# A change to a kernel

A Trainium2 kernel in raw Bass. Each change is traced through the code before it is run; then its result is given, and at the end why.

## The inputs

From the reference program:

~~~python
D_MODEL = 1024
BATCH = 1
SEQ = 1024
DEPTH = 2
DEC_BATCH = 8
DEC_SEQ = 8
PAST_LEN = 8192
PAGE_SIZE = 128
N_EVEN = (DEPTH + 1) // 2
N_ODD = DEPTH // 2
HG_HEADS = 4
HG_KDIM = 128
HG_VDIM = D_MODEL // 2 // HG_HEADS
HG_QDIM = HG_HEADS * HG_KDIM
HG_WIDTH = HG_HEADS * HG_VDIM
MLA_HEADS = 4
QK_NOPE = 128
QK_ROPE = 64
V_HEAD = 128
Q_LORA = 384
KV_LORA = 256
LAT_DIM = KV_LORA + QK_ROPE
MLA_WIDTH = MLA_HEADS * V_HEAD
MLA_SCALE = (QK_NOPE + QK_ROPE) ** -0.5
ROPE_THETA = 10000.0
Q_BLOCK = 128
NEG_BIG = -1e30
TINY = 1e-30
GLA_HEADS = 4
GLA_KEY = D_MODEL // 2
GLA_VAL = D_MODEL
GLA_HK = GLA_KEY // GLA_HEADS
GLA_HV = GLA_VAL // GLA_HEADS
GATE_RANK = 16
GATE_TAU = 16.0
D_FF = 4 * D_MODEL
CHUNK = 64
EPS = 1e-6
EVEN_SPLIT = [HG_QDIM, HG_QDIM, HG_WIDTH, HG_WIDTH, Q_LORA, KV_LORA, QK_ROPE]
EVEN_COLS = sum(EVEN_SPLIT)
ODD_SPLIT = [GLA_KEY, GLA_KEY, GLA_VAL, GLA_VAL, GATE_RANK]
ODD_COLS = sum(ODD_SPLIT)
kernel_name = 'hybrid_hgrn2_mla_gla_decode_step'
~~~

The reference program's inputs, by name, type and shape:

~~~text
x_prompt: float32 [1, 1024, 1024]
x_sample: float32 [8, 8, 1024]
cache_mla: float32 [1, 640, 128, 320]
state_hgrn: float32 [1, 8, 4, 128, 128]
state_gla: float32 [1, 8, 4, 128, 256]
page_table: int32 [8, 64]
norm_mix: float32 [2, 1024]
norm_mlp: float32 [2, 1024]
norm_final: float32 [1024]
w_in_even: float32 [1, 1024, 2752]
lower_bounds: float32 [1, 512]
hgrn_norm: float32 [1, 128]
q_norm: float32 [1, 384]
w_uq: float32 [1, 384, 768]
kv_norm: float32 [1, 256]
w_uk: float32 [1, 4, 256, 128]
w_uv: float32 [1, 4, 256, 128]
w_out_even: float32 [1, 1024, 1024]
w_in_odd: float32 [1, 1024, 3088]
w_alpha2: float32 [1, 16, 512]
b_alpha: float32 [1, 512]
gla_norm: float32 [1, 256]
w_out_odd: float32 [1, 1024, 1024]
w_up: float32 [2, 1024, 4096]
w_down: float32 [2, 4096, 1024]
~~~

## The kernel

This version passes the check below. Parts that the changes do not touch are left out, as marked.

~~~python
import math
from contextlib import ExitStack
import numpy as np
import concourse.bass as bass
from concourse import mybir
F32 = mybir.dt.float32
F32R = mybir.dt.float32r
I32 = mybir.dt.int32
ACT = mybir.ActivationFunctionType
ALU = mybir.AluOpType
AX = mybir.AxisListType
P = 128
# ... lines 13 to 15 left out
NB, TS = 8, 8
# ... lines 17 to 24 left out
Q_LORA, KV_LORA, ROPE = 384, 256, 64
LAT = KV_LORA + ROPE
PAGES = 64
# ... lines 28 to 40 left out
class Stage:
    def __init__(self, nc, name):
        self.nc, self.name, self.stack, self.sems = nc, name, ExitStack(), []
    def __enter__(self):
        return self
    def __exit__(self, *a):
        self.stack.__exit__(*a)
        self.nc.clear_and_free_semaphores(self.sems)
        self.nc.all_engine_barrier()
    def sb(self, name, shape, dt=F32):
        return self.stack.enter_context(self.nc.sbuf_tensor(f"{self.name}_{name}", shape, dt))
    def sb_twice(self, name, shape):
        rounded = self.sb(name, shape, F32R)
        size = 4 * math.prod(shape[1:])
        return rounded, self.nc.alloc_sbuf_tensor_at(f"{self.name}_{name}_plain", shape, F32, offset=self.nc.sbuf_base - size)
    def ps(self, name, shape, dt=F32):
        return self.stack.enter_context(self.nc.psum_tensor(f"{self.name}_{name}", shape, dt))
# ... lines 58 to 64 left out
    def block(self):
        return self.stack.enter_context(self.nc.Block())
# ... lines 67 to 72 left out
def keep_running(pe, K, bank, count):
    for _ in range(count):
        pe.matmul(bank[:, 0:P], K.ident[:], K.ident[:], start=True, stop=True)
# ... lines 76 to 78 left out
def load_stage(nc, K, following):
    TILES = 9
    def rows(tile):
        return P if tile < 8 else NS
    with Stage(nc, "load") as s:
        xin = s.sb("xin", [P, TILES, D])
        tp = [s.ps(f"tp{i}", [P, 4, P]) for i in range(4)]
        const_in, ident_in, xin_in = s.sem("const_in"), s.sem("ident_in"), [s.sem(f"xin_in{i}") for i in range(TILES)]
# ... lines 87 to 101 left out
        def _(pool):
            pool.memset(K.ones[:], 1.0)
# ... lines 104 to 109 left out
        def _(pe):
            pe.wait_ge(ident_in, 16)
            for tile in range(TILES):
                n, i = rows(tile), tile % 2
                pe.wait_ge(xin_in[tile], 16)
                for half in range(2):
                    if tile >= 2:
                        pe.wait_ge(copied_lo if half == 0 else copied_hi, tile - 1)
                    for k in range(4):
                        c = (4 * half + k) * P
                        last = pe.transpose(tp[2 * i + half][:, k, 0:n], xin[0:n, tile, c:c + P], K.ident[0:n, 0:n])
                    last.then_inc(turned, 1)
            pe.wait_ge(copied_hi, 8)
            keep_running(pe, K, tp[3][:, 0, :], 4)
        def copy_out(eng, copy, half, copied):
            for tile in range(TILES):
                n = rows(tile)
                eng.wait_ge(turned, 2 * tile + half + 1)
                copy(K.xT[:, 4 * half:4 * half + 4, tile * P:tile * P + n], tp[2 * (tile % 2) + half][:, :, 0:n]
                     ).then_inc(copied, 1)
        @block.scalar
        def _(act):
# ... lines 132 to 137 stand in the diff
            copy_out(dve, lambda o, x: dve.tensor_copy(o, x), 1, copied_hi)
def store_stage(nc, K):
    with Stage(nc, "store") as s:
        y, sq = s.sb("y", [P, 4, D]), s.sb("sq", [P, D])
        mean, root, rstd = s.sb("mean", [P, 9]), s.sb("root", [P, 9]), s.sb("rstd", [P, 9])
        weight = s.sb("weight", [P, D])
        tp = [s.ps(f"tp{i}", [P, D]) for i in range(4)]
        weight_in = s.sem("weight_in")
        turned, squared, rooted, inverted, normed = (s.sem(n) for n in ("turned", "squared", "rooted", "inverted", "normed"))
        y_out = [s.sem(f"y_out{i}") for i in range(4)]
        block = s.block()
        yp, ys = K.y_prompt, K.y_sample
        TILES = 9
        def rows(tile):
            return P if tile < 8 else NS
        @block.tensor
        def _(pe):
            for tile in range(TILES):
                if tile >= 4:
                    pe.wait_ge(normed, tile - 3)
                for k in range(KD):
                    last = pe.transpose(tp[tile % 4][0:rows(tile), k * P:(k + 1) * P],
                                        K.xT[:, k, tile * P:tile * P + rows(tile)], K.ident[:])
# ... lines 161 to 193 left out
class Norm:
    SUMS = [(0, 512), (512, 512), (1024, NS)]
    REST = KD - 1
    def __init__(self, s, K, sq, own=None):
        self.K, self.sq, self.own = K, sq, own
# ... lines 199 to 207 left out
    def pe(self, pe, parts):
# ... lines 209 to 212 left out
        for c in parts:
# ... lines 214 to 217 left out
            pe.matmul(out, self.K.ones[:], self.K.acc[:, t0:t0 + tn], start=True, stop=True).then_inc(self.mean_in, 1)
# ... lines 219 to 229 left out
        self.K, self.sq = K, sq
# ... lines 231 to 241 left out
def split_x(K, norm, x_hi, x_lo):
    def high(act, k, done):
        act.activation(x_hi[:, k, :], K.xT[:, k, :], ACT.Copy, scale=K.norms[:, norm, k:k + 1]).then_inc(done, 1)
# ... lines 245 to 248 left out
class FirstWeights:
# ... lines 250 to 254 left out
    def high(self, act, i):
        raw, hi, _ = self.half(i)
        act.activation(hi, raw, ACT.Copy).then_inc((self.half_hi, self.hi_done)[i], 1)
# ... lines 258 to 283 left out
    for step in range(KD + LAG):
# ... lines 285 to 303 left out
def mlp_stage(nc, K, name, norm, w_up, w_down, following):
# ... lines 305 to 321 left out
    with Stage(nc, name) as s:
# ... lines 323 to 341 left out
        copied, read, relued, squared, formed = (s.sem(n) for n in ("copied", "read", "relued", "squared", "formed"))
# ... lines 343 to 480 left out
        def _(act):
            def w_high(i):
# ... lines 483 to 498 left out
                act.activation(slot(i)[0], src, ACT.Copy).then_inc(whi_done, 1)
            def x_high(p):
                n = at[p]
                for kt in range(4):
                    if p in FIRST_FORMS:
                        odd, half = FIRST_FORMS[p]
                        k = 2 * kt + odd
                        act.activation(f_hi[:, n, kt, :], x_part(k, half), ACT.Copy, scale=w_norm(k)).then_inc(xhi_done, 1)
                    else:
# ... lines 508 to 511 left out
                        act.activation(f_hi[:, n, kt, :], src, ACT.Copy).then_inc(xhi_done, 1)
            def scale_b11():
                for kt in range(4):
                    act.activation(lo_plain[:, at[7], kt, :], x_part(2 * kt, 0), ACT.Copy, scale=w_norm(2 * kt)).then_inc(scaled, 1)
# ... lines 516 to 521 left out
            def copy(m, p):
                act.wait_ge(done, step_up[m, p] + 1)
                if p == 1:
# ... lines 525 to 527 left out
                    act.activation(two(b11), read_x(X[m % 2]), ACT.Copy).then_inc(copied, 1)
                elif p == 6:
                    if m:
                        act.wait_ge(out["b12"], 16 * m)
                    act.activation(two(b12), read_x(X[m % 2]), ACT.Copy).then_inc(copied, 1)
                else:
# ... lines 534 to 536 left out
                    act.activation(two(b22), read_x(Z), ACT.Copy).then_inc(copied, 1)
# ... lines 538 to 544 left out
            def a_high(b, n):
                act.wait_ge(a_in[b % 2][n], 16 * (b // 2 + 1))
                hi, _, plain = a_form(b, n)
                act.activation(hi, plain, ACT.Copy).then_inc(ahi_done, 1)
# ... lines 549 to 808 left out
        def _(pe):
# ... lines 810 to 814 left out
            def wait_low_form(p, kt):
                if p in (6, 7):
                    pe.wait_ge(xlo_pool, 4 * (6, 7).index(p) + kt + 1)
                else:
                    pe.wait_ge(xlo_dve, 4 * (1, 2, 5, 3, 4).index(p) + kt + 1)
# ... lines 820 to 844 left out
            def means():
                pe.wait_ge(last_added, 1)
                for c, (t0, tn) in enumerate(Norm.SUMS):
                    pe.matmul(mean_bank(c), K.ones[:], K.acc[:, t0:t0 + tn], start=True, stop=True).then_inc(mean_in, 1)
# ... lines 849 to 876 left out
            for v, p in DOWN:
# ... lines 878 to 886 left out
                if v % GROUPS == 0:
                    if b == 0:
                        pe.wait_ge(alo_dve, 2 * (n + 1))
                    elif n in ON_DVE:
                        pe.wait_ge(alo_dve, 2 * (N + len(ON_DVE) * (b - 1) + ON_DVE.index(n) + 1))
                    else:
                        pe.wait_ge(alo_pool, len(ON_POOL) * (b - 1) + ON_POOL.index(n) + 1)
# ... lines 894 to 896 left out
def even_stage(nc, K, M, following):
# ... lines 898 to 908 left out
    with Stage(nc, "even") as s:
# ... lines 910 to 926 left out
        M.z_stored = [16 * len(STORED[i::2]) for i in range(2)]
# ... lines 928 to 934 left out
        def store_index(g):
            return STORED.index(g)
# ... lines 937 to 973 left out
        def _(act):
            def split(g):
                i = g % 2
                act.activation(w_hi[:, i, :, :], raw[i], ACT.Copy).then_inc(hi_done, 1)
# ... lines 978 to 1090 left out
        def _(pe):
# ... lines 1092 to 1103 left out
            def mean(n, name):
# ... lines 1105 to 1107 left out
                for c, (t0, tn) in enumerate(Norm.SUMS):
# ... lines 1109 to 1111 left out
                    pe.matmul(norm.psum[c % 2][:, 0:tn], K.ones[:], sums[n][:, t0:t0 + tn], start=True, stop=True
# ... lines 1113 to 1121 left out
def latent_stage(nc, K, M):
# ... lines 1123 to 1142 left out
    with Stage(nc, "latent") as s:
# ... lines 1144 to 1182 left out
        def _(pe):
# ... lines 1184 to 1201 left out
            for h in range(HEADS):
                b = bank(("wt", h))
                for k in range(2):
                    last = pe.transpose(b[:, k * P:(k + 1) * P], M.wuk[:, 2 * h + k, :], K.ident[:])
                last.then_inc(filled, 1)
            for n in range(8):
                h, side = n // 2, n % 2
                b = bank(("kn", n))
                for k in range(2):
                    last = pe.matmul(b[:], M.wuk[:, 2 * h + k, :], M.ckv[:, k, side * 512:side * 512 + 512],
# ... lines 1212 to 1226 left out
            for n in range(9):
                b, rows = bank(("rows", n)), (P if n < 8 else NS)
                for k in range(2):
                    pe.transpose(b[0:rows, k * P:(k + 1) * P], M.ckv[:, k, n * P:n * P + rows], K.ident[:])
                pe.transpose(b[0:rows, KV_LORA:LAT], M.kpe[0:ROPE, n * P:n * P + rows], K.ident[0:ROPE, 0:ROPE]
# ... lines 1232 to 1239 left out
        def copies(eng, copy, name, done):
# ... lines 1241 to 1248 left out
            elif kind == "rows" and n < 8:
                last = copy(M.rows[:, n, :], b[:, 0:LAT])
            elif kind == "rows":
                last = copy(M.rows_new[:], b[0:NS, 0:LAT])
# ... lines 1253 to 1259 left out
        def _(act):
            def copy(o, x):
                return act.activation(o, x, ACT.Copy)
# ... lines 1263 to 1290 left out
        def _(dve):
            def turn(name):
                _, m, c = name
                t0, tn = CHUNKS[c]
                n = read_rot.index(name)
# ... lines 1296 to 1339 left out
def cached_rows(K):
    return K.cache.rearrange("g (u r) c -> (g u) (r c)", r=4)
def prompt_attention_stage(nc, K, M):
    TILES = [(h, qt) for h in range(HEADS) for qt in (range(8) if h % 2 == 0 else range(7, -1, -1))]
# ... lines 1344 to 1350 left out
    with Stage(nc, "pattn") as s:
# ... lines 1352 to 1365 left out
        pages, unit = s.sb("pages", [P, NB * PAGES], I32), s.sb("unit", [P, 1])
        table_in, index_made, starts_in, q_silu, clamped = (s.sem(n) for n in (
            "table_in", "index_made", "starts_in", "q_silu", "clamped"))
        page_in = [s.sem(f"page_in{i}") for i in range(M.AHEAD)]
        block = s.block()
        @block.sync
        def _(sp):
            sp.dma_start(pages[:], K.page_table.broadcast_to([P, NB * PAGES])).then_inc(table_in, 16)
            sp.dma_start(unit[:], K.c_unit).then_inc(table_in, 16)
            sp.dma_start(K.xT[:, 7, :], K.c_starts).then_inc(starts_in, 16)
            sp.dma_start(K.rows_prompt.rearrange("(i p) c -> p i c", p=P), M.rows[:]).then_inc(rows_out, 16)
            sp.dma_start(K.rows_sample, M.rows_new[:]).then_inc(rows_out, 16)
            for h in range(HEADS):
                sp.wait_ge(o_out, 8 * h + 8)
                sp.dma_start(K.mix[512 + h * P:512 + (h + 1) * P, 0:SEQ], o[:, h % 2, :]).then_inc(stored[h % 2], 16)
            sp.wait_ge(rows_out, 32)
        @block.gpsimd
        def _(pool):
            parts = M.index.shape[1] * P // pages.shape[1] // 8
            pool.wait_ge(table_in, 32)
            for n in range(parts):
                of = slice(32 * n, 32 * n + 32)
                pool.tensor_scalar(M.index[of, :], pages[of, n::parts], 32.0, unit[of, 0:1], ALU.mult, ALU.add
# ... lines 1389 to 1395 stand in the diff
            pool.wait_ge(q_silu, 1)
            pool.tensor_scalar(hq, hq, P ** -0.5, None, ALU.mult)
            for g in range(M.AHEAD):
                pool.wait_ge(page_in[g], 16)
        @block.vector
        def _(dve):
            def soften(n):
                (h, qt), x = TILES[n], n % 2
                dve.wait_ge(scored, n + 1)
                d = S[x][:, qt * P:(qt + 1) * P]
                dve.tensor_tensor(d, d, diag[:], ALU.add).then_inc(masked, 1)
                dve.wait_ge(masked, n + 1)
                dve.tensor_reduce(top[:, x:x + 1], S[x][:, 0:(qt + 1) * P], AX.X, ALU.max).then_inc(topped, 1)
                dve.wait_ge(topped, n + 1)
                dve.tensor_scalar(ntop[:, x:x + 1], top[:, x:x + 1], -SCALE, None, ALU.mult).then_inc(ntopped, 1)
            def divide(n):
                (h, qt), x = TILES[n], n % 2
                dve.wait_ge(expd, n + 1)
                dve.reciprocal(rden[:, x:x + 1], den[:, x:x + 1]).then_inc(inverted, 1)
# ... lines 1415 to 1439 left out
        def _(act):
# ... lines 1441 to 1447 left out
            def copy_lo(n):
# ... lines 1449 to 1453 left out
                act.activation(pT[:, x, 0:m, :], PT[:, 0:m, :], ACT.Copy).then_inc(out_lo, 1)
            def copy_o(n):
# ... lines 1456 to 1459 left out
                act.activation(o[:, h % 2, qt * P:(qt + 1) * P], O[x][:, 0:P], ACT.Copy).then_inc(o_out, 1)
            softmax(0)
            for i in range(2):
                for to, frm in ((ROPE, 0), (0, ROPE)):
                    act.activation(swapped[to:to + ROPE, i, :], M.qpe[frm:frm + ROPE, i, HALF:SEQ], ACT.Copy
# ... lines 1465 to 1473 left out
        def _(pe):
            def score(n):
# ... lines 1476 to 1485 left out
                for c, (k0, kn) in enumerate(chunks):
                    side = own if not wide(n) else c
                    of = slice(ROPE * side, ROPE * side + ROPE)
                    if side == own:
# ... lines 1490 to 1494 left out
            def turn(n):
# ... lines 1496 to 1501 left out
                for k in range(qt + 1):
                    last = pe.transpose(PT[:, k, :], p[:, x, k * P:(k + 1) * P], K.ident[:])
# ... lines 1504 to 1524 left out
def even_mix_stage(nc, K, M):
    Q = HEADS * TS
    GR, BL = 4, 4
    STEPS = NB * PAGES // (GR * BL)
    PER = STEPS // NB
    GROUPS = STEPS * GR
    RING = 12
# ... lines 1532 to 1535 left out
    ROWF = BL * LAT
# ... lines 1537 to 1559 left out
                    uses.extend((("m", h, c), "A") for c in range(NC))
                    uses.append((("S", h, 1), "D"))
        for step in range(STEPS):
            if step:
                uses.append((("p", step - 1), "A"))
            if step + 1 < STEPS:
                uses.extend((("k", step + 1, u), "D" if u in DVE_UNITS else "A") for u in range(UNITS))
            of_slot(2 * step + 1)
        uses.append((("p", STEPS - 1), "A"))
        return uses
    USES = banks_in_order()
    at = {name: n for n, (name, _) in enumerate(USES)}
    copies = {"A": 0, "D": 0}
    copied_at = {}
    for name, reader in USES:
        if name[0] not in "US":
            copies[reader] += 1
            copied_at[name] = copies[reader]
    def sigmoids_at(step):
        return any(2 * step + LEAD - SLOTS * h == 14 for h in range(HEADS))
    with Stage(nc, "mix") as s:
        lat = s.sb("lat", [P, RING - M.AHEAD, ROWF])
        keys = s.sb("keys", [P, UNITS, 512])
        index = M.index
        q = s.sb("q", [P, 6, NB, Q])
        fold, acc, m, den, pn, m_new, den_new = M.fold, M.acc, M.m, M.den, M.pn, M.m_new, M.den_new
        p, pT = s.sb("p", [P, 512]), s.sb("pT", [P, BL, P])
        gm, nm, alpha, gsum = (s.sb(n, [P, STEPS]) for n in ("gm", "nm", "alpha", "gsum"))
        nm_new = s.sb("nm_new", [Q, NB])
        newmask = p[0:Q, :].rearrange("q (b t) -> q b t", b=NB)
        sn = pT[0:Q, :, :].rearrange("q n t -> q (n t)").rearrange("q (b t) -> q b t", b=NB)
        hq, logf, hk, hb, soft, q_dec = (K.xT[:, i, :] for i in (M.HQ, M.LOGF, M.HK, M.HB, 4, 5))
        x = [K.xT[:, 6, :], K.xT[:, 7, :]]
        gate_sig, ho = x
        dec = s.sb("dec", [P, 2, T])
        sq, rstd = dec[:, 0, :], dec[:, 1, :]
        vg = s.sb("vg", [P, T])
        k_tok, v_tok = s.sb("k_tok", [P, C + 1, P]), s.sb("v_tok", [P, C + 1, P])
        a = s.sb("a", [P, C + 1, P])
        state, s0 = s.sb("state", [P, C, P]), s.sb("s0", [P, NB, P])
        v_own = s.sb("v_own", [NS, NB, P])
        levels, starts, own = s.sb("levels", [P, L, P], I32), s.sb("starts", [P, T]), s.sb("own", [NS, NB])
        last_dec = s.sb("last_dec", [P, C + NB])
        w_norm, lb = s.sb("w_norm", [P, 1]), M.lb
# ... lines 1604 to 1608 left out
        lat_in = [s.sem(f"lat_in{i}") for i in range(RING)]
# ... lines 1610 to 1620 left out
            "k_sig", "q_sig", "f_sig", "gate_sigged", "f_mixed", "f_clamped", "k_ready"))
        q_silu, q_ready, logged, clamped, b_made, k_diff, expb_out, k_decay = (s.sem(n) for n in (
            "q_silu", "q_ready", "logged", "clamped", "b_made", "k_diff", "expb_out", "k_decay"))
        q_dec_made, k_dec_made, diffed, decayed, x_made, paired, a_out = (s.sem(n) for n in (
            "q_dec_made", "k_dec_made", "diffed", "decayed", "x_made", "paired", "a_out"))
        s_made, h_valued, h_o_out, rstd_out, own_made, us_out = (s.sem(n) for n in (
            "s_made", "h_valued", "h_o_out", "rstd_out", "own_made", "us_out"))
        gate_made, normed, final, last_made = (s.sem(n) for n in ("gate_made", "normed", "final", "last_made"))
        s.take_over(M.o_stored)
        block = s.block()
        def row(base, h):
            return slice(base + h * P, base + (h + 1) * P)
        def half(ap, m, second):
            n = ap.shape[-1]
            return ap.rearrange("p (n m) -> p n m", m=2 * m)[:, :, m:2 * m] if second else \
                ap.rearrange("p (n m) -> p n m", m=2 * m)[:, :, 0:m]
        def width(n):
            return T if n + 1 < LS else SEQ
        def ring_slot(i):
            return M.lat[:, i, :] if i < M.AHEAD else lat[:, i - M.AHEAD, :]
        def latents(step, j):
            return ring_slot((step * GR + j) % RING)
        def bank_of(name):
            return KB[at[name] % KT]
        def filled(name):
            return turned, at[name] + 1
        def emptied(name):
            kind, h, n = name if len(name) == 3 else (*name, 0)
            if kind == "U":
                return s_made, C * h + UC * n + UC
            if kind == "S":
                return us_out, 2 * h + n + 1
            return (read_dve if kind == "k" and n in DVE_UNITS else read_act), copied_at[name]
        @block.sync
        def _(sp):
            sp.dma_start(newmask, K.c_newmask).then_inc(mask_in, 16)
            sp.dma_start(starts[:], K.c_starts).then_inc(h_const, 16)
            sp.dma_start(levels[:], K.c_levels).then_inc(h_const, 16)
            sp.dma_start(own[:], K.c_own).then_inc(h_const, 16)
            sp.dma_start(vg[:], K.z[row(Z_I, 0), :]).then_inc(v_in, 16)
            for i in range(2):
                sp.wait_ge(M.o_stored[i], 16 * HEADS // 2)
            sp.dma_start(s0[:], K.state_hgrn[0][:, 0, :, :].rearrange("b k v -> k b v")).then_inc(s0_in, 16)
            def store_s0(h):
# ... lines 1665 to 1690 left out
            sp.wait_ge(x_made, 7 * HEADS)
            sp.wait_ge(paired, L * HEADS)
            sp.wait_ge(*filled(("d", HEADS - 1, 2)))
            sp.wait_ge(diffed, 7 * HEADS)
            sp.wait_ge(ho_stored, 16 * (HEADS - 1))
            for h in range(HEADS - 1):
                sp.dma_start(K.xT[:, h, :], K.mix[row(0, h), :]).then_inc(row_back, 16)
            for h, free in enumerate((None, None, (h_valued, 2 * HEADS), (gate_made, HEADS))):
                if free is not None:
                    sp.wait_ge(*free)
                sp.dma_start(K.xT[:, 3 + h, 0:SEQ], K.mix[row(4 * P, h), 0:SEQ]).then_inc(row_back, 16)
            store_s0(HEADS - 1)
            sp.wait_ge(state_stored, 16 * HEADS)
            sp.wait_ge(s0_stored, 16 * HEADS)
            sp.wait_ge(row_back, 16 * (2 * HEADS - 1))
        @block.gpsimd
        def _(pool):
            with nc.allow_non_contiguous_dma(reason="norm weights, once"):
                pool.dma_start(w_norm[:], K.hgrn_norm[0].rearrange("(c p) -> p c", p=P)).then_inc(h_norm, 16)
# ... lines 1710 to 1716 stand in the diff
                pool.tensor_tensor(hq, hq, soft, ALU.mult).then_inc(q_silu, 1)
                pool.wait_ge(q_silu, h)
                pool.tensor_scalar(hq, hq, P ** -0.5, None, ALU.mult).then_inc(q_ready, 1)
            def difference(h, n):
                if n == 0:
                    if h:
                        pool.wait_ge(b_made, h)
                        pool.wait_ge(*filled(("m", h - 1, NC - 1)))
                if n == 1 and h:
                    pool.wait_ge(normed, h)
                if n >= 2:
                    pool.wait_ge(x_made, 7 * h + n - 1)
                w, d = width(n), LEVELS[n]
                blocks = hb[:, 0:w].rearrange("p (n m) -> p n m", m=2 * d)
                pool.tensor_tensor(dec[:, n % 2, 0:w].rearrange("p (n m) -> p n m", m=2 * d), blocks,
                                   blocks[:, :, d - 1:d].broadcast_to([P, w // (2 * d), 2 * d]),
                                   ALU.subtract).then_inc(diffed, 1)
            def own_values(h):
                pool.wait_ge(*emptied(("v", h, 2)))
# ... lines 1736 to 1762 left out
                slot(2 * step)
                if step and step + 2 < STEPS:
                    pool.wait_ge(valued, step)
                    fetch(step + 2)
                slot(2 * step + 1)
        @block.tensor
        def _(pe):
            def bank(name):
                if at[name] >= KT:
                    pe.wait_ge(*emptied(USES[at[name] - KT][0]))
                return bank_of(name)
            def turn_keys(step, u):
                b = bank(("k", step, u))
                side, part_of = u // 5, u % 5
                if part_of == 0:
                    for j in (2 * side, 2 * side + 1):
                        g = step * GR + j
                        if g >= M.AHEAD:
# ... lines 1781 to 1787 stand in the diff
                pe.wait_ge(*emptied(("k", step, ACT_UNITS[-1])))
                pe.wait_ge(*emptied(("k", step, DVE_UNITS[-1])))
                if step:
                    pe.wait_ge(expd, step)
                for f, part_of in enumerate(FORMS):
                    odd = f // 3
                    for j in range(GR):
                        end = pe.matmul(S[j * Q:(j + 1) * Q, odd * 256:(odd + 1) * 256], q[:, f, b, :],
                                        keys[:, 5 * (j // 2) + part_of, (j % 2) * 256:(j % 2) * 256 + 256],
                                        start=(f == 0), stop=(f == len(FORMS) - 1))
                end.then_inc(scored, 1)
            def turn_p(step):
                b = bank(("p", step))
                pe.wait_ge(expd, step + 1)
                for n in range(BL):
                    end = pe.transpose(b[:, n * P:(n + 1) * P], p[:, n * P:(n + 1) * P], K.ident[:])
                end.then_inc(turned, 1)
            def value(step):
# ... lines 1806 to 1813 left out
                for r in range(BL):
                    for j in range(GR):
                        end = pe.matmul(O[j * Q:(j + 1) * Q, 0:KV_LORA], pT[:, place[r], j * Q:(j + 1) * Q],
                                        latents(step, j)[:, r * LAT:r * LAT + KV_LORA], start=(r == 0), stop=(r == BL - 1))
                end.then_inc(valued, 1)
            def turn_tokens(h, kind, src):
                for g in range(3):
                    b = bank((kind, h, g))
                    for i in range(4 if g < 2 else 1):
                        t0 = (4 * g + i) * P
                        tn = min(P, T - t0)
                        end = pe.transpose(b[0:tn, i * P:(i + 1) * P], src[:, t0:t0 + tn], K.ident[:])
# ... lines 1826 to 1871 left out
            def head_end(h):
# ... lines 1873 to 1879 left out
                for c, (t0, tn) in enumerate(CHUNKS):
                    b = bank(("m", h, c))
                    pe.matmul(b[:, 0:tn], K.ones[:], sq[:, t0:t0 + tn], start=True, stop=True).then_inc(turned, 1)
# ... lines 1883 to 1932 left out
        def _(act):
            def copy_keys(step, u):
# ... lines 1935 to 1937 left out
                act.activation(keys[:, u, :], bank_of(("k", step, u))[:], ACT.Copy).then_inc(read_act, 1)
# ... lines 1939 to 1948 left out
            def copy_p(step):
# ... lines 1950 to 1954 left out
                act.activation(pT[:].rearrange("p n q -> p (n q)"), bank_of(("p", step))[:], ACT.Copy).then_inc(read_act, 1)
# ... lines 1956 to 1989 left out
            def copy_tokens(h, kind, tok):
                for g in range(3):
                    act.wait_ge(*filled((kind, h, g)))
                    b = bank_of((kind, h, g))
                    if g < 2:
                        act.activation(tok[:, 4 * g:4 * g + 4, :].rearrange("p c k -> p (c k)"), b[:], ACT.Copy
                                       ).then_inc(read_act, 1)
                    else:
                        act.activation(tok[0:NS, C, :], b[0:NS, 0:P], ACT.Copy).then_inc(read_act, 1)
# ... lines 1999 to 2007 left out
            def head_out(h):
                act.wait_ge(a_out, L * h + L)
                act.wait_ge(h_valued, 2 * h + 1)
                act.activation(ho[:, 0:SEQ], HB[:].rearrange("p c t -> p (c t)"), ACT.Copy)
                act.activation(sq[:, 0:SEQ], HB[:].rearrange("p c t -> p (c t)"), ACT.Square)
                act.wait_ge(h_valued, 2 * h + 2)
                act.activation(ho[:, SEQ:T], o_sample, ACT.Copy)
# ... lines 2015 to 2048 left out
            def shift(form, to, chunk, frm):
                act.activation(q[to:to + ROPE, form, :, :],
                               M.qs[frm:frm + ROPE, chunk, :, :, :].rearrange("p b h t -> p b (h t)"), ACT.Copy).then_inc(q_made, 1)
# ... lines 2052 to 2090 left out
        def _(dve):
# ... lines 2092 to 2096 left out
            def maxima(step):
                col, before = slice(step, step + 1), slice(step - 1, step)
                dve.wait_ge(scored, step + 1)
                out = m if step % PER == 0 else gm
                dve.tensor_reduce(out[:, col], S[:], AX.X, ALU.max).then_inc(gm_made, 1)
                dve.wait_ge(gm_made, step + 1)
                if step % PER == 0:
                    dve.tensor_scalar(nm[:, col], m[:, col], -SCALE, None, ALU.mult).then_inc(topped, 1)
                else:
                    dve.tensor_tensor(m[:, col], m[:, before], gm[:, col], ALU.max)
                    dve.tensor_scalar(nm[:, col], gm[:, col], m[:, before], -SCALE, ALU.max, ALU.mult).then_inc(topped, 1)
            def gather(step):
                col, before = slice(step, step + 1), slice(step - 1, step)
# ... lines 2110 to 2116 left out
                dve.scalar_tensor_tensor(out=den[:, col], in0=den[:, before], scalar=alpha[:, col], in1=gsum[:, col],
                                         op0=ALU.mult, op1=ALU.add)
                dve.scalar_tensor_tensor(out=acc[:, b, :], in0=acc[:, b, :], scalar=alpha[:, col], in1=O[:, 0:KV_LORA],
# ... lines 2120 to 2170 left out
            def keep(h, li):
                dve.wait_ge(paired, L * h + li + 1)
                if li == 0:
                    if h:
                        dve.wait_ge(h_valued, 2 * h)
                    for g in range(2):
                        dve.copy_predicated(a[:, 4 * g:4 * g + 4, :], levels[:, 0:1, :].broadcast_to([P, 4, P]),
                                            HB[:, 4 * g:4 * g + 4, :])
                    dve.copy_predicated(a[0:NS, C, 0:NS], levels[0:NS, 0, 0:NS], pair[0]).then_inc(a_out, 1)
                    return
                d = LEVELS[li - 1]
                n = P // (2 * d)
                dve.wait_ge(a_out, L * h + li)
                end = dve.copy_predicated(
                    a[:, 0:C, :].rearrange("p c (n m) -> p c n m", m=2 * d)[:, :, :, d:2 * d],
                    half(levels[:, li, :], d, True).unsqueeze(1).broadcast_to([P, C, n, d]),
                    HB[:].rearrange("p c (n m) -> p c n m", m=2 * d)[:, :, :, d:2 * d])
                if li < LS:
                    end = dve.copy_predicated(half(a[0:NS, C, 0:NS], d, True), half(levels[0:NS, li, 0:NS], d, True),
                                              half(pair[li % 2], d, True))
                end.then_inc(a_out, 1)
# ... lines 2192 to 2228 left out
            def slot(n, last_keys=None):
                for h in range(HEADS):
# ... lines 2231 to 2241 left out
                    if own_slot == (4 if h else 7):
                        keep(h, 0)
                    if 8 <= own_slot <= 14:
                        keep(h, own_slot - 7)
# ... lines 2246 to 2264 left out
            dve.tensor_tensor(fold[:], K.ident[:, 0:Q], K.ident[:, Q:2 * Q], ALU.add).then_inc(fold_made, 1)
            for n in (2, 3):
                dve.wait_ge(fold_made, n - 1)
                dve.tensor_tensor(fold[:], fold[:], K.ident[:, n * Q:(n + 1) * Q], ALU.add).then_inc(fold_made, 1)
# ... lines 2269 to 2299 left out
def odd_stage(nc, K, G, following):
# ... lines 2301 to 2333 left out
    with Stage(nc, "odd") as s:
# ... lines 2335 to 2422 left out
        def _(act):
            def split(g):
                i, w = g % 2, cols(g)
                act.activation(w_hi[:, i, :, 0:w], raw[i][:, :, 0:w], ACT.Copy).then_inc(hi_done, 1)
# ... lines 2427 to 2607 left out
def gla_stage(nc, K, G):
# ... lines 2609 to 2653 left out
    with Stage(nc, "gla") as s:
# ... lines 2655 to 2802 left out
        def _(pe):
# ... lines 2804 to 2823 left out
            def turn_keys(h):
                pe.wait_ge(k_in, 16 * h + 16)
                for g in range(3):
                    b = bank(("k", h, g))
                    for n in range(4 if g < 2 else 1):
                        t0 = (4 * g + n) * P
                        tn = min(P, T - t0)
                        end = pe.transpose(b[0:tn, n * P:(n + 1) * P], k_dec[:, t0:t0 + tn], K.ident[:])
                    end.then_inc(filled, 1)
            def turn_values(h):
                pe.wait_ge(v_in, 16 * h + 16)
                for g in range(5):
                    b = bank(("v", h, g))
                    for n in range(4 if g < 4 else 2):
# ... lines 2838 to 2840 left out
                        end = pe.transpose(b[0:tn, n * P:(n + 1) * P], v[:, vc, t0:t0 + tn], K.ident[:])
# ... lines 2842 to 2851 left out
            def values(h, part):
                vc, side = part // 2, part % 2
# ... lines 2854 to 2856 left out
                for n in range(4):
                    c = 4 * side + n
# ... lines 2859 to 2884 left out
            def means(h):
                pe.wait_ge(o_summed, h + 1)
                for c, (t0, tn) in enumerate(CHUNKS):
                    pe.matmul(bank(("m", h, c))[:, 0:tn], K.ones[:], early_sq[:, 0, t0:t0 + tn], start=True, stop=True
# ... lines 2889 to 2909 left out
        def _(act):
            def value_out(h, part):
                vc, side = part // 2, part % 2
                b, t = bank_of(("o", h, part)), slice(side * 512, side * 512 + 512)
# ... lines 2914 to 2918 left out
                act.activation(o_of(h)[:, vc, t], b[:], ACT.Copy).then_inc(o_read, 1)
                act.activation(sq_of(h)[:, vc, t], b[:], ACT.Square).then_inc(read_act, 1)
            def sample_out(h):
# ... lines 2922 to 2925 left out
                act.activation(o_of(h)[:, :, SEQ:T], b, ACT.Copy)
# ... lines 2927 to 2929 left out
            def copy_keys(h):
                for g in range(3):
# ... lines 2932 to 2935 left out
                    if g < 2:
                        act.activation(k_tok[:, 4 * g:4 * g + 4, :].rearrange("p c k -> p (c k)"), b[:], ACT.Copy
                                       ).then_inc(read_act, 1)
                    else:
                        act.activation(k_tok[0:NS, C, :], b[0:NS, 0:P], ACT.Copy).then_inc(read_act, 1)
            def copy_values(h):
# ... lines 2942 to 2944 left out
                for g in range(5):
                    wait_filled(act, ("v", h, g))
                    b = bank_of(("v", h, g))
                    if g < 4:
                        act.activation(v_tok[:, 2 * g:2 * g + 2, :].rearrange("p c k -> p (c k)"), b[:], ACT.Copy
                                       ).then_inc(read_act, 1)
                    else:
                        act.activation(v_tok[0:NS, C, :], b[0:NS, 0:V], ACT.Copy).then_inc(read_act, 1)
# ... lines 2953 to 2979 left out
        def _(dve):
            def keep(h, li):
                dve.wait_ge(paired, L * h + li + 1)
                a_h = a[:, h % 2, :, :]
                if li == 0:
                    if h >= 2:
                        wait_filled(dve, ("os", h - 2, 0))
                    else:
                        dve.wait_ge(cleared, h + 1)
                    for g in range(2):
                        dve.copy_predicated(a_h[:, 4 * g:4 * g + 4, :], levels[:, 0:1, :].broadcast_to([P, 4, P]),
                                            HB[:, 4 * g:4 * g + 4, :])
                    dve.copy_predicated(a_h[0:NS, C, 0:NS], levels[0:NS, 0, 0:NS], pair[0]).then_inc(a_out, 1)
                    return
                d = LEVELS[li - 1]
                n = P // (2 * d)
                dve.wait_ge(a_out, L * h + li)
                end = dve.copy_predicated(
                    a_h[:, 0:C, :].rearrange("p c (n m) -> p c n m", m=2 * d)[:, :, :, d:2 * d],
                    half(levels[:, li, :], d, True).unsqueeze(1).broadcast_to([P, C, n, d]),
                    HB[:].rearrange("p c (n m) -> p c n m", m=2 * d)[:, :, :, d:2 * d])
                if li < LS:
                    end = dve.copy_predicated(half(a_h[0:NS, C, 0:NS], d, True), half(levels[0:NS, li, 0:NS], d, True),
                                              half(pair[li % 2], d, True))
                end.then_inc(a_out, 1)
# ... lines 3005 to 3052 left out
            for p in range(HEADS + 1):
                for i in range(SLOTS):
                    if p < HEADS:
                        keep(p, i)
# ... lines 3057 to 3065 left out
def even_out_stage(nc, K, M, following):
    N, GR = KD, 4
# ... lines 3068 to 3070 left out
    def count(g, c):
        return ORDER.index((g, c)) + 1 if g < 2 else 3 * g + c + 1
    with Stage(nc, "evenout") as s:
# ... lines 3074 to 3127 left out
        def _(act):
            def high(k):
                act.activation(x_hi[:, k, columns(k)], K.xT[:, SLOT[k], columns(k)], ACT.Copy).then_inc(xhi_done, 1)
            def split(g):
# ... lines 3132 to 3134 left out
                act.activation(w_hi[:, g % 2, :, :], raw[g % 2], ACT.Copy).then_inc(hi_done, 1)
# ... lines 3136 to 3145 left out
            for b in range(NB):
                end = act.activation(M.pn[:, b, :], M.pn[:, b, :], ACT.Copy, scale=share_new[:, b:b + 1])
            end.then_inc(pn_shared, 1)
            act.wait_ge(joined, 1)
            act.activation(ot[:, 0, :], A[:, 0:KV_LORA], ACT.Copy).then_inc(joined_out, 1)
            high(4)
            act.wait_ge(ot_made, 1)
            act.activation(outT[:, 0, :, :].rearrange("p h (b t) -> p b h t", b=NB),
                           A[:, 0:NB * Q].rearrange("p (b h t) -> p b h t", b=NB, h=HEADS), ACT.Copy).then_inc(ot_out, 1)
# ... lines 3155 to 3157 left out
            act.activation(x_hi[:, HEADS:KD, SEQ:T], o, ACT.Copy).then_inc(xhi_done, 1)
# ... lines 3159 to 3164 left out
        def _(dve):
# ... lines 3166 to 3175 left out
            dve.tensor_tensor(part[:].rearrange("b (j q) -> b j q", q=Q), maxima,
                              top[:].unsqueeze(1).broadcast_to([NB, GR + 1, Q]), ALU.subtract).then_inc(merged, 1)
# ... lines 3178 to 3186 left out
            dve.tensor_tensor(weight[:].rearrange("b (j q) -> b j q", q=Q), weight[:].rearrange("b (j q) -> b j q", q=Q),
                              total[:, 1:2, :].broadcast_to([NB, GR + 1, Q]), ALU.mult).then_inc(weighed, 1)
# ... lines 3189 to 3219 left out
        def _(pe):
# ... lines 3221 to 3237 left out
            pe.transpose(A[0:NB, 0:P], M.m[:, ends], K.ident[:])
            pe.transpose(A[0:NB, P:P + Q], M.m_new[:], K.ident[0:Q, 0:Q])
            pe.transpose(A[0:NB, 256:256 + P], M.den[:, ends], K.ident[:])
            pe.transpose(A[0:NB, 256 + P:256 + P + Q], M.den_new[:], K.ident[0:Q, 0:Q]).then_inc(last_turned, 1)
# ... lines 3242 to 3245 left out
            pe.transpose(A[:, 0:NB], weight[:, 0:P], K.ident[0:NB, 0:NB])
            pe.transpose(A[0:Q, 256:256 + NB], weight[:, P:P + Q], K.ident[0:NB, 0:NB]).then_inc(back_turned, 1)
            early(0, 1)
            pe.wait_ge(pn_shared, 1)
            for b in range(NB):
                end = pe.transpose(B[0:NS, b * Q:(b + 1) * Q], M.pn[:, b, :], K.ident[0:Q, 0:Q])
# ... lines 3252 to 3256 left out
            for r, to in enumerate((A, B)):
                for j in range(GR):
                    pe.matmul(to[j * Q:(j + 1) * Q, 0:KV_LORA], sel[:, GR * r + j, :], M.acc[:, GR * r + j, :], start=True, stop=False)
                for j in range(GR):
                    end = pe.matmul(to[j * Q:(j + 1) * Q, 0:KV_LORA], pnT[:, GR * r + j, :], M.rows_new[0:NS, 0:KV_LORA],
# ... lines 3262 to 3267 left out
            for c, to in enumerate((A, B)):
                for r in range(2):
                    end = pe.transpose(to[:, r * P:(r + 1) * P], ot[:, r, c * P:(c + 1) * P], K.ident[:])
# ... lines 3271 to 3295 left out
def odd_out_stage(nc, K, G, following):
    N, VC, LAST = KD, 2, 6
    V = VC * P
    with Stage(nc, "oddout") as s:
# ... lines 3300 to 3343 left out
        def _(act):
            def high(k):
                if k >= LAST:
                    act.wait_ge(final, k - LAST + 1)
                act.activation(x_hi[:, k, :], K.xT[:, k, :], ACT.Copy).then_inc(xhi_done, 1)
            def split(g):
# ... lines 3350 to 3352 left out
                act.activation(w_hi[:, g % 2, :, :], raw[g % 2], ACT.Copy).then_inc(hi_done, 1)
# ... lines 3354 to 3411 left out
        def _(pe):
            def means(parts):
                pe.wait_ge(o_summed, 1)
                for c in parts:
# ... lines 3416 to 3418 left out
                    pe.matmul(mean[c % 2][:, 0:tn], K.ones[:], G.last_sq[:, 0, t0:t0 + tn], start=True, stop=True
# ... lines 3420 to 3440 left out
                    means((0, 1))
            for g in range(2, N):
                pe.wait_ge(lo_done, g + 1)
                for c, (t0, tn) in enumerate(CHUNKS):
                    pe.wait_ge(evacuated, 3 * (g - 2) + c + 1)
                    for k in range(KD):
                        last = mm3(pe, bank[g % 2][c][:, 0:tn], w_hi[:, g % 2, k, :], w_lo[:, g % 2, k, :],
                                   x_hi[:, k, t0:t0 + tn], x_lo[:, k, t0:t0 + tn], k == 0, k == KD - 1)
                    last.then_inc(summed, 1)
            pe.wait_ge(logged, NC)
            keep_running(pe, K, mean[0], 4)
def first_mixers(nc, K, between, following):
    with ExitStack() as stack:
        M = Kit()
        def keep(on, name, shape, dt=F32):
            return on.enter_context(nc.sbuf_tensor(f"mla_{name}", shape, dt))
        M.wuv, M.rows_new = keep(stack, "wuv", [P, 2, HEADS, P]), keep(stack, "rows_new", [NS, LAT])
        M.ckv_new, M.kpe_new = keep(stack, "ckv_new", [P, 2, NS]), keep(stack, "kpe_new", [P, NS])
        M.qs = keep(stack, "qs", [P, 3, NB, HEADS, TS])
        M.AHEAD = 4
        M.HQ, M.LOGF, M.HK, M.HB, M.SIG = 0, 1, 2, 3, 6
        M.lb = keep(stack, "lb", [P, 5, HEADS])
        M.lat, M.index = keep(stack, "lat", [P, M.AHEAD, 4 * LAT]), keep(stack, "index", [P, NB * PAGES // 4], I32)
        with ExitStack() as prompt:
            M.diag = keep(prompt, "diag", [P, P])
            M.w_uq, M.wuk = keep(prompt, "w_uq", [P, 3, HEADS, 192]), keep(prompt, "wuk", [P, 2 * HEADS, P])
            M.cos, M.sin, M.rot = (keep(prompt, n, [P, w]) for n, w in (("cos", T), ("sin", T), ("rot", P)))
            even_stage(nc, K, M, between)
            M.ckv, M.kpe = K.xT[:, 3:5, :], K.xT[:, 5, :]
            M.rows, M.qn, M.qpe = (keep(prompt, n, w) for n, w in (
                ("rows", [P, 8, LAT]), ("qn", [P, HEADS, T]), ("qpe", [P, 2, T])))
            M.kn, M.v = keep(prompt, "kn", [P, HEADS, SEQ]), keep(prompt, "v", [P, 8, HEADS * P])
            latent_stage(nc, K, M)
            prompt_attention_stage(nc, K, M)
        Q, M.PER = HEADS * TS, PAGES // 16
        M.fold, M.acc = keep(stack, "fold", [P, Q]), keep(stack, "acc", [P, NB, KV_LORA])
        M.m, M.den = keep(stack, "m", [P, NB * M.PER]), keep(stack, "den", [P, NB * M.PER])
        M.pn, M.m_new, M.den_new = keep(stack, "pn", [Q, NB, NS]), keep(stack, "m_new", [Q, NB]), keep(stack, "den_new", [Q, NB])
        even_mix_stage(nc, K, M)
        even_out_stage(nc, K, M, following)
def second_mixer(nc, K, between, following):
    with ExitStack() as stack:
        G = Kit()
        def keep(name, shape, dt=F32):
            return stack.enter_context(nc.sbuf_tensor(f"gla_{name}", shape, dt))
        G.FB = 8
        G.f, G.starts = keep("f", [P, G.FB, T]), keep("starts", [P, T])
        G.last_dec, G.own = keep("last_dec", [P, HEADS, SEQ // P + NB]), keep("own", [NS, NB])
        L = len(LEVELS) + 1
        G.levels = G.starts[:, 0:L * P].bitcast(I32).rearrange("p (l t) -> p l t", l=L)
        G.w_norm, G.rstd = keep("w_norm", [P, 2]), keep("rstd", [P, T])
        G.last_gate, G.last_sq, G.last_o = (G.f[:, i:i + 2, :] for i in (0, 2, 4))
        odd_stage(nc, K, G, between)
        gla_stage(nc, K, G)
        odd_out_stage(nc, K, G, following)
def program(nc, K):
    with ExitStack() as stack:
        def keep(name, shape, dt=F32):
# ... lines 3499 to 3504 stand in the diff
            return w[:, 0:P].rearrange("(k p) n -> p k n", p=P)
        even_in, even_out, odd_out = K.w_in_even[0], K.w_out_even[0], K.w_out_odd[0]
        odd_in = K.w_in_odd[0][:, G_R:G_R + P]
        load_stage(nc, K, columns(even_in))
        first_mixers(nc, K, columns(even_out), columns(K.w_up[0]))
        mlp_stage(nc, K, "mlp0", 1, K.w_up[0], K.w_down[0], columns(odd_in))
        second_mixer(nc, K, columns(odd_out), columns(K.w_up[1]))
        mlp_stage(nc, K, "mlp1", 3, K.w_up[1], K.w_down[1], None)
        store_stage(nc, K)
def constants():
    f = np.float32
    pos = np.concatenate([np.arange(SEQ)] + [PAGES * P + np.arange(TS)] * NB)
    inv = (ROPE_THETA ** (-np.arange(ROPE // 2) / (ROPE // 2))).astype(f)
    ang = (pos.astype(f)[None, :] * inv[:, None]).astype(np.float64)
    cos = np.tile(np.cos(ang), (4, 1)).astype(f)
    sin = np.tile(np.concatenate([-np.sin(ang), np.sin(ang)]), (2, 1)).astype(f)
    rot = np.zeros((P, P), f)
    rot[np.arange(P) ^ (ROPE // 2), np.arange(P)] = 1
    i = np.arange(P)
# ... lines 3524 to 3529 left out
    starts = np.ones((P, T), f)
    starts[:, 0:SEQ:P] = 0
    starts[:, SEQ::TS] = 0
    return dict(c_ident=np.eye(P, dtype=f), c_cos=cos, c_sin=sin, c_rot=rot, c_causal=causal,
                c_newmask=np.where(seen, 0, NEG).astype(f), c_levels=np.stack(pairs, 1).astype(np.int32),
                c_starts=starts, c_own=(tok[:, None] // TS == np.arange(NB)[None, :]).astype(f),
                c_unit=(i % 32).astype(f)[:, None])
OUTPUTS = dict(y_prompt=(1, SEQ, D), y_sample=(NB, TS, D), mla_rows_prompt=(1, 1, SEQ, LAT),
               mla_rows_sample=(1, NB, TS, LAT), hgrn_state_prompt=(1, 1, HEADS, P, P),
# ... lines 3539 to 3541 left out
    K = Kit()
    K.x_prompt, K.x_sample = a["x_prompt"][0], a["x_sample"].rearrange("b t d -> (b t) d")
    K.cache, K.page_table = a["cache_mla"][0], a["page_table"].rearrange("(a b) p -> a (b p)", a=1)
    K.state_hgrn, K.state_gla = a["state_hgrn"], a["state_gla"]
    K.norm_mix, K.norm_mlp, K.norm_final = a["norm_mix"], a["norm_mlp"], a["norm_final"]
    K.w_in_even, K.w_out_even, K.w_in_odd, K.w_out_odd = a["w_in_even"], a["w_out_even"], a["w_in_odd"], a["w_out_odd"]
    K.w_up, K.w_down, K.w_uq, K.w_uk, K.w_uv = a["w_up"], a["w_down"], a["w_uq"], a["w_uk"], a["w_uv"]
    K.q_norm, K.kv_norm, K.hgrn_norm, K.gla_norm = a["q_norm"], a["kv_norm"], a["hgrn_norm"], a["gla_norm"]
    K.lower_bounds, K.w_alpha2, K.b_alpha = a["lower_bounds"], a["w_alpha2"], a["b_alpha"]
    K.c_ident, K.c_cos, K.c_sin, K.c_rot, K.c_causal = a["c_ident"], a["c_cos"], a["c_sin"], a["c_rot"], a["c_causal"]
    K.c_newmask, K.c_levels, K.c_starts, K.c_own = a["c_newmask"], a["c_levels"], a["c_starts"], a["c_own"]
    K.c_unit = a["c_unit"]
    K.z = nc.dram_tensor("projections", [Z_ROWS, T], F32, kind="Internal").ap()
    K.mix = nc.dram_tensor("mixed", [D, T], F32, kind="Internal").ap()
    K.forms = nc.dram_tensor("forms", [HEADS, len(LEVELS) + 2, P, T], F32, kind="Internal").ap()
    K.hidden = nc.dram_tensor("hidden", [len(PRODUCTS), FF // (2 * P), P, T // 2], F32, kind="Internal").ap()
    K.x_save = nc.dram_tensor("residual", [P, KD, T], F32, kind="Internal").ap()
    K.y_prompt, K.y_sample = o["y_prompt"][0], o["y_sample"].rearrange("b t d -> (b t) d")
    K.rows_prompt = o["mla_rows_prompt"][0, 0]
    K.rows_sample = o["mla_rows_sample"][0].rearrange("b t c -> (b t) c")
    K.hgrn_prompt, K.hgrn_sample = o["hgrn_state_prompt"][0, 0], o["hgrn_state_sample"][0]
    K.gla_prompt, K.gla_sample = o["gla_state_prompt"][0, 0], o["gla_state_sample"][0]
# ... lines 3564 to 3575 left out
~~~

## The check

Each version is built for the chip and then run in the instruction-level simulator with its race detector on. The run must end, and the outputs must be finite and agree with the reference within bounds. A version can fail by a data race, a semaphore race, a deadlock, NaN or inf, wrong values, a read of memory that it has not written, or a refusal by the build. The simulator fills memory that was never written with NaN and refuses most reads of bytes that still belong to an earlier tile.

## Change 1, to the kernel above

~~~diff
--- before.py
+++ after.py
@@ -132,6 +132,8 @@
             act.dma_start(K.ident[:], K.c_ident).then_inc(ident_in, 16)
             for tile in range(1, TILES, 2):
                 fetch(act, tile)
+            act.wait_ge(ident_in, 16)
+            act.activation(K.ident_r[:], K.ident[:], ACT.Copy)
             copy_out(act, lambda o, x: act.activation(o, x, ACT.Copy), 0, copied_lo)
         @block.vector
         def _(dve):
@@ -1389,7 +1391,7 @@
                                    ).then_inc(index_made, 1)
             pool.wait_ge(index_made, parts)
             for g in range(M.AHEAD):
-                pool.indirect_dma_start(M.lat[:, g, :], None, cached_rows(K),
+                pool.indirect_dma_start(M.lat[:, g, :].bitcast(F32R), None, cached_rows(K).bitcast(F32R),
                                         bass.IndirectOffsetOnAxis(ap=M.index[:, g:g + 1], axis=0)).then_inc(page_in[g], 16)
             hq = K.xT[:, M.HQ, :]
             pool.tensor_tensor(hq, hq, K.xT[:, M.SIG, :], ALU.mult).then_inc(q_silu, 1)
@@ -1710,7 +1712,7 @@
             def fetch(step):
                 for j in range(GR):
                     g = step * GR + j
-                    pool.indirect_dma_start(ring_slot(g % RING), None, cached_rows(K),
+                    pool.indirect_dma_start(ring_slot(g % RING).bitcast(F32R), None, cached_rows(K).bitcast(F32R),
                                             bass.IndirectOffsetOnAxis(ap=index[:, g:g + 1], axis=0)).then_inc(lat_in[g % RING], 16)
             def prepare_q(h):
                 pool.wait_ge(q_sig, h)
@@ -1781,7 +1783,7 @@
                             pe.wait_ge(lat_in[g % RING], 16 * (g // RING + (g % RING >= M.AHEAD)))
                 for i in range(4):
                     col = (i % 2) * 2 * LAT + part_of * P
-                    end = pe.transpose(b[:, i * P:(i + 1) * P], latents(step, 2 * side + i // 2)[:, col:col + P], K.ident[:])
+                    end = pe.transpose(b[:, i * P:(i + 1) * P].bitcast(F32R), latents(step, 2 * side + i // 2)[:, col:col + P].bitcast(F32R), K.ident_r[:])
                 end.then_inc(turned, 1)
             def score(step):
                 b = step // PER
@@ -3499,6 +3501,7 @@
             return stack.enter_context(nc.sbuf_tensor(name, shape, dt))
         K.xT = keep("xT", [P, KD, T])
         K.ident, K.ones = keep("ident", [P, P]), keep("ones", [P, P])
+        K.ident_r = keep("ident_r", [P, P], F32R)
         K.norms, K.eps = keep("norms", [P, 4, KD]), keep("eps", [P, 1])
         K.first, K.acc = keep("first", [P, KD * P]), keep("acc", [P, T])
         def columns(w):
~~~

### Trace

1. The hunks in order.
- Hunk 1, `load_stage`, ScalarE: adds `act.wait_ge(ident_in, 16)` and a Copy from `K.ident` into `K.ident_r`, with no increment.
- Hunk 2, `prompt_attention_stage`, GpSimd: the gather into `M.lat[:, g, :]`, g = 0..3, views both sides as F32R; semaphore `page_in[g]`.
- Hunk 3, `even_mix_stage`, GpSimd `fetch`: the same views on `ring_slot(g % RING)`; semaphore `lat_in[g % RING]`.
- Hunk 4, `turn_keys`, TensorE: output bank slice and `latents(...)` viewed as F32R, identity becomes `K.ident_r`.
- Hunk 5, `program`: allocates `ident_r`, [128, 128] F32R, for the whole program.

2. Hunk 1, the read. Has `K.ident` landed? `act.dma_start(K.ident[:], K.c_ident).then_inc(ident_in, 16)` is the only printed increment of `ident_in`, and the new wait asks for the full 16. TensorE's `pe.wait_ge(ident_in, 16)` is met by the same single DMA, so two waiters add no ambiguity. The new instruction and the transposes both only read `K.ident`.

3. Hunk 1, the neighbours. Before it stand the `fetch` DMAs of tiles 1, 3, 5, 7 into `xin`; after it `copy_out` reads `tp[...]` and writes `K.xT`. Neither touches `ident_r`. Can the new wait close a cycle? It depends only on a DMA that ScalarE has already issued. `copied_lo` gains no increment, so `pe.wait_ge(copied_lo ..., tile - 1)` counts as before: 1 at tile 2, 7 at tile 8.

4. Hunk 1, the write against its first reader. The Copy signals nothing; is it ordered before `turn_keys`? `Stage.__exit__` ends with `self.nc.all_engine_barrier()`, and four of these (load, even, latent, pattn) lie between the write and the mix stage. There is also a semaphore chain: nine later ScalarE copies increment `copied_lo` on completion, and the Trainium skill, "PSUM — Partial Sum Buffer", states that the ScalarE queue is strict FIFO. All 128 × 128 elements are written under the name `ident_r`, and values 0 and 1 survive any rounding.

5. Hunks 2 and 3, legality. The Trainium skill, "DMA: Bandwidth & Descriptors", says that a float32r source is read as float32, so a float32r destination always casts, and that casting is confined to the GpSimd queue. Both gathers are `pool.indirect_dma_start`, which meets that condition. The element size stays 4 bytes, so a row of `cached_rows(K)` is still 4 × 320 = 1280 elements, equal to `4 * LAT` of `M.lat` and `ROWF` of `lat`. Indices in `M.index` address the same rows. Whether a cast combines with a gather, the Trainium skill does not say; this stays open as a build risk.

6. Hunks 2 and 3, counts. STEPS = 8 × 64 / 16 = 32, so g runs 0..127. The wait is `16 * (g // RING + (g % RING >= M.AHEAD))`. For g = 4: slot 4, first fill, 16. For g = 12: slot 0, whose first fill (g = 0) went to `page_in[0]`, so 16 × 1 = 16, the first `lat_in[0]` increment. For g = 64: slot 4, fills 4, 16, ..., 64 make six, 16 × (5 + 1) = 96. For g = 127: slot 7, eleven fills, 16 × 11 = 176. Refills are held by `pool.wait_ge(valued, step)`: `fetch(3)` at step 1 overwrites slots 0..3 after `value(0)` completes. The counts agree and the diff alters none.

7. Hunk 4, operands. `col = (i % 2) * 2 * LAT + part_of * P` gives 0 at the start and at most 640 + 512 = 1152, ending at 1280, inside the slot. The four outputs fill columns 0..511 of one 2 KiB bank with 4-byte elements, which meets the PSUM write rule. Output, data and identity all carry F32R, fitting a transpose that writes its input dtype uncast. Every producer of these inputs now writes F32R: the gathers and the Copy. `copy_keys` reads the bank as F32 through `bank_of(...)`, the same bytes, with `turned` still on `end`.

8. Aliasing and values. `value(step)` reads `latents(step, j)` as plain F32 after an F32R write. The kernel has `sb_twice` to give rounded data a second plain tensor; here a `bitcast` on one tensor serves instead, and whether the builder checks this mix is not in the printed lines. If the cast rounds, cached keys and values lose low mantissa bits. That error averages over 8192 positions and reaches only the sample outputs; the bounds are not printed.

9. Hunk 5, space. Growth is 128 × 4 = 512 bytes per partition. The largest stages' allocations are left out, so no total can be formed. `sb_twice` takes its offset from `sbuf_base`, so it follows the shift.

10. Weighing. No race, miscount or unwritten read follows from the printed lines. Possible faults, in the order met: a build refusal of the F32R gather or transpose, or of 512 more bytes; then rounding beyond the bounds. None is shown. The riskiest new access is TensorE's read of `K.ident_r`, written without an increment, and `self.nc.all_engine_barrier()` closes it. The forecast is a pass.

Verdict before the run: it passes the check (chance of passing: 66 in 100).

### Result

The version passed the check.

## Why change 1 passed

A near version read memory that it had not written, or went out of bounds:

~~~text
RuntimeError: Attempt to read data for sbuf tensor ident_r_49 (id: 8) accessed memory that's potentially conflicting with
  - ident (line 3505, 
~~~

From that version to this one (the hunks that bear on the fault; 5 others are left out):

~~~diff
--- before.py
+++ after.py
@@ -133,4 +133,6 @@
             for tile in range(1, TILES, 2):
                 fetch(act, tile)
+            act.wait_ge(ident_in, 16)
+            act.activation(K.ident_r[:], K.ident[:], ACT.Copy)
             copy_out(act, lambda o, x: act.activation(o, x, ACT.Copy), 0, copied_lo)
         @block.vector
@@ -1786,5 +1784,5 @@
                 for i in range(4):
                     col = (i % 2) * 2 * LAT + part_of * P
-                    end = pe.transpose(b[:, i * P:(i + 1) * P].bitcast(F32R), latents_r(step, 2 * side + i // 2)[:, col:col + P], K.ident_r[:])
+                    end = pe.transpose(b[:, i * P:(i + 1) * P].bitcast(F32R), latents(step, 2 * side + i // 2)[:, col:col + P].bitcast(F32R), K.ident_r[:])
                 end.then_inc(turned, 1)
             def score(step):
@@ -3505,7 +3501,6 @@
             return stack.enter_context(nc.sbuf_tensor(name, shape, dt))
         K.xT = keep("xT", [P, KD, T])
-        K.ident = keep("ident", [P, P])
-        K.ident_r = nc.alloc_sbuf_tensor_at("ident_r", [P, P], F32R, offset=nc.sbuf_base - 4 * P)
-        K.ones = keep("ones", [P, P])
+        K.ident, K.ones = keep("ident", [P, P]), keep("ones", [P, P])
+        K.ident_r = keep("ident_r", [P, P], F32R)
         K.norms, K.eps = keep("norms", [P, 4, KD]), keep("eps", [P, 1])
         K.first, K.acc = keep("first", [P, KD * P]), keep("acc", [P, T])
~~~

The weak point was `K.ident_r`, the new identity operand of the `turn_keys` transposes. Here it has its own allocation, `keep("ident_r", [P, P], F32R)`. `act.activation(K.ident_r[:], K.ident[:], ACT.Copy)` fills all 128 × 128 elements under that name, after `act.wait_ge(ident_in, 16)` has seen the one identity DMA complete. `self.nc.all_engine_barrier()` at four stage exits (load, even, latent, pattn) puts that write before the mix stage.

The near version placed `ident_r` on top of `ident` with `alloc_sbuf_tensor_at("ident_r", ..., offset=nc.sbuf_base - 4 * P)`, the same 512 bytes per partition, and had no Copy. The only writer was `act.dma_start(K.ident[:], K.c_ident)`, under the other name. The message reports a read of `ident_r_49` conflicting with `ident`. The reader is likely the transpose in `turn_keys`, the only printed reader; the message names no instruction.

The rule comes from the message and the check: the simulator refuses most reads under one tensor's name of bytes that belong to another tensor. The aliased bytes did hold the identity, so the message shows no wrong data; the near version on a chip is not run. The pass settles the simulator's rule only: the F32R gathers and transposes on a chip are not run.

The trace in hindsight. Step 4 decided it: it asked who writes `ident_r` under that name and found the Copy, ordered by `all_engine_barrier()`. The waits of step 6 recount to 16, 16, 96 and 176, and the 1152 and 1280 of step 7 hold.

The result settles the open doubts for the build and the simulator: the casting gather (step 5), the F32 read in `value(step)` after an F32R write and the rounding (step 8), and the 512 bytes (step 9). Step 7 took `part_of` up to 4 from `u % 5`; steps 2, 8 and 9 rested partly on left-out lines.

To carry over. When a change needs an existing SBUF tensor in another dtype, check who writes the bytes under the name that is read. Most reads of a second tensor placed over the first with `alloc_sbuf_tensor_at` and never written under its own name are refused by the simulator, while a filled separate tensor passed here.
